# A change to a kernel

A Trainium2 kernel in Tile for eight cores. Each change is traced through the code before it is run; then its result is given, and at the end why.

## The inputs

From the reference program:

~~~python
D_MODEL = 1024
BATCH = 1
SEQ = 2048
DEPTH = 1
POOL_WIDTH = 256
POOL_GROUPS = 4
POOL_WINDOWS = (2, 4, 8, 16)
POOL_GROUP_DIM = POOL_WIDTH // POOL_GROUPS
HGRN_HEADS = 4
HGRN_DK = 64
HGRN_DV = 64
HGRN_WIDTH = HGRN_HEADS * HGRN_DV
HGRN_CHUNK = 64
MIN_F = 1e-20
CONV_WIDTH = 256
CONV_K = 3
DIFF_HEADS = 4
DIFF_DH = 64
DIFF_WIDTH = DIFF_HEADS * 2 * DIFF_DH
Q_BLOCK = 128
N_BRANCH = 4
EPS = 1e-6
NEG = -1e30
IN_SPLITS = (
    POOL_WIDTH, POOL_WIDTH,
    HGRN_HEADS * HGRN_DK, HGRN_HEADS * HGRN_DK, HGRN_WIDTH, HGRN_WIDTH,
    CONV_WIDTH, CONV_WIDTH, CONV_WIDTH, CONV_WIDTH,
    DIFF_WIDTH, DIFF_WIDTH, DIFF_WIDTH, DIFF_WIDTH,
    N_BRANCH * D_MODEL,
)
D_IN = sum(IN_SPLITS)
IN_OFFSETS = tuple(int(v) for v in np.cumsum(IN_SPLITS)[:-1])
kernel_name = "hybrid_pool_hgrn2_conv_diffattn_block"
_drawn_inputs = setup_float32
def setup_float32(seed: int = 0) -> dict:
    key = jax.random.key(0)
    ks = jax.random.split(key, 20)
    def nrm(k, shape, s):
        return jax.random.normal(k, shape, jnp.float32) * s
    D = D_MODEL
    return {
        "x": nrm(ks[0], (BATCH, SEQ, D), 1.0),
        "c": nrm(ks[1], (BATCH, D), 1.0),
        "w_ada": nrm(ks[2], (DEPTH, D, 3 * D), 0.5 * D ** -0.5),
        "b_ada": nrm(ks[3], (DEPTH, 3 * D), 0.02),
        "g_pre": 1.0 + nrm(ks[4], (DEPTH, D), 0.1),
        "g_post": 1.0 + nrm(ks[5], (DEPTH, D), 0.1),
        "w_in": nrm(ks[6], (DEPTH, D, D_IN), D ** -0.5),
        "pool_w": nrm(ks[7], (DEPTH, POOL_GROUPS, POOL_GROUP_DIM, POOL_GROUP_DIM), POOL_GROUP_DIM ** -0.5),
        "pool_scale": 1.0 + nrm(ks[8], (DEPTH, POOL_WIDTH), 0.1),
        "hgrn_lb": nrm(ks[9], (DEPTH, HGRN_HEADS * HGRN_DK), 1.0),
        "hgrn_norm": 1.0 + nrm(ks[10], (DEPTH, HGRN_DV), 0.1),
        "conv_w": nrm(ks[11], (DEPTH, CONV_K, CONV_WIDTH), CONV_K ** -0.5),
        "diff_lam": nrm(ks[12], (DEPTH, 4, DIFF_DH), 0.1),
        "diff_norm": 1.0 + nrm(ks[13], (DEPTH, 2 * DIFF_DH), 0.1),
        "w_merge_pool": nrm(ks[14], (DEPTH, POOL_WIDTH, D), POOL_WIDTH ** -0.5),
        "w_merge_hgrn": nrm(ks[15], (DEPTH, HGRN_WIDTH, D), HGRN_WIDTH ** -0.5),
        "w_merge_conv": nrm(ks[16], (DEPTH, CONV_WIDTH, D), CONV_WIDTH ** -0.5),
        "w_merge_diff": nrm(ks[17], (DEPTH, DIFF_WIDTH, D), DIFF_WIDTH ** -0.5),
        "w_out": nrm(ks[18], (DEPTH, D, D), D ** -0.5),
    }
def setup_float32(seed=0):
    import zlib
    import numpy as np
    out = dict(_drawn_inputs(seed))
    spreads = {}
    factors = {'pool_scale': 4.326, 'hgrn_norm': 3.684, 'diff_lam': 8.0, 'diff_norm': 4.211}
    for name, (base, spread) in spreads.items():
        noise = np.random.default_rng([zlib.crc32(name.encode()), seed]).standard_normal(out[name].shape)
        drawn = base * np.exp(spread * noise) if base else spread * noise
        out[name] = __import__('jax').numpy.asarray(drawn.astype(out[name].dtype))
    for name, factor in factors.items():
        out[name] = (out[name] * factor).astype(out[name].dtype)
    return out
def setup_inputs():
    return {k: jnp.asarray(v).astype(jnp.bfloat16) for k, v in setup_float32(0).items()}
~~~

## The kernel

This version passes the check below. Parts that the changes do not touch are left out, as marked.

~~~python
import contextlib
import numpy as np
import ml_dtypes
import concourse.bass as bass
from concourse import mybir
from concourse.kernels.custom_comms.mesh import (
    tile_mesh_allgather_device,
    tile_mesh_alltoall_device,
)
BF = mybir.dt.bfloat16
F32 = mybir.dt.float32
U8 = mybir.dt.uint8
AF = mybir.ActivationFunctionType
OP = mybir.AluOpType
# ... lines 15 to 18 left out
O_DQ, O_DK, O_DV, O_DG, O_MG = 2560, 3072, 3584, 4096, 4608
def input_shard_spec():
    eight = ("core_a", "core_b", "hbm")
    return {"w_ada": (None, None, eight), "b_ada": (None, eight)}
def _tables():
    s = np.arange(128)[:, None]
    t = np.arange(128)[None, :]
# ... lines 26 to 39 stand in the diff
        rows = slice(64 * (g % 2), 64 * (g % 2) + 64)
# ... lines 41 to 47 stand in the diff
    nc = tc.nc
    V, S, G, T, DMA = nc.vector, nc.scalar, nc.gpsimd, nc.tensor, nc.sync
    ET = mybir.EngineType
    out = outs[0]
    x = ins["x"][0]
    w_in = ins["w_in"][0]
# ... lines 54 to 57 left out
    pid = DMA.partition_id()
    pid_v = V.partition_id()
    def cols(lo, width):
        return w_in[:, lo : lo + width].rearrange("(k p) c -> p k c", p=128)
    def dcols(base, step, width):
        return w_in[:, bass.ds(step + base, width)].rearrange("(k p) c -> p k c", p=128)
    with contextlib.ExitStack() as stack:
        cst = stack.enter_context(tc.sbuf_pool(name="cst", bufs=1))
        big = stack.enter_context(tc.sbuf_pool(name="big", bufs=1))
        wrow = stack.enter_context(tc.sbuf_pool(name="wrow", bufs=3))
        tmp = stack.enter_context(tc.sbuf_pool(name="tmp", bufs=2))
        tm1 = stack.enter_context(tc.sbuf_pool(name="tm1", bufs=1))
        ptp = stack.enter_context(tc.sbuf_pool(name="ptp", bufs=3))
        p_g = stack.enter_context(tc.psum_pool(name="p_g", bufs=2))
        p_mm = stack.enter_context(tc.psum_pool(name="p_mm", bufs=1))
        p_s = stack.enter_context(tc.psum_pool(name="p_s", bufs=2))
        p_pv = stack.enter_context(tc.psum_pool(name="p_pv", bufs=1))
        p_ms = stack.enter_context(tc.psum_pool(name="p_ms", bufs=1))
        stack.enter_context(
            tc.manual_schedule(engines={ET.PE, ET.Activation, ET.DVE, ET.SP, ET.Pool})
        )
        def sync_dep(later, earlier):
            tc.add_manual_dep(
                later.ins, earlier.ins.name,
                mybir.DependencyInfo(mybir.DependencyClass.Sync, mybir.DependencyReason.DATA),
                reason="keep the exchange ahead on the queues",
            )
        def mm_tile(shape=(128, 512), dt=F32):
            return p_mm.tile(list(shape), dt, name="mm", tag="mm")
        def g_tile(shape=(128, 512), dt=F32):
            return p_g.tile(list(shape), dt, name="gt", tag="gt")
        def s_tile(shape=(128, 512), dt=F32):
            return p_s.tile(list(shape), dt, name="sp", tag="sp")
        def ms_tile(shape=(128, 512), dt=F32):
            return p_ms.tile(list(shape), dt, name="ms", tag="ms")
        early = tc.sbuf_pool(name="early", bufs=1)
        ear = early.__enter__()
        def wchunk(lo, n=512):
            t = wrow.tile([128, 8, 512], BF, name="wr", tag="wr")
            i = DMA.dma_start(out=t[:, :, 0:n], in_=cols(lo, n))
            return t, i
        NR = 28
        crow = ear.tile([16, 128], BF, name="crow")
# ... lines 101 to 112 stand in the diff
        xo = cst.tile([128, 2, 1024], BF, name="xo")
        DMA.dma_start(out=xo[:, 0], in_=x[bass.ds(pid * 128, 128), :])
        wd, _ = wchunk(O_DG)
        DMA.dma_start(out=xo[:, 1], in_=x[bass.ds(pid * 128 + 1024, 128), :])
        smr = ear.tile([16, 128], BF, name="smr")
# ... lines 118 to 120 left out
        DMA.dma_start(out=smr[0:2], in_=ins["pool_scale"][0].rearrange("(k p) -> k p", p=128))
        DMA.dma_start(out=smr[2:8], in_=ins["conv_w"][0].rearrange("t (k p) -> (t k) p", p=128))
        DMA.dma_start(out=smr[8:9], in_=ins["diff_norm"][0].unsqueeze(0))
        DMA.dma_start(
            out=smr[9:10].rearrange("a (k p) -> a k p", k=2),
            in_=ins["hgrn_norm"][0].unsqueeze(0).unsqueeze(0).to_broadcast([1, 2, 64]),
        )
        lam_in = cst.tile([128, 4, 64], BF, name="lam_in")
        DMA.dma_start(out=lam_in[:], in_=ins["diff_lam"][0].partition_broadcast(128))
        gpost = ear.tile([1, 1024], BF, name="gpost")
        DMA.dma_start(out=gpost[:], in_=ins["g_post"][0].unsqueeze(0))
        for q in range(2):
            r = slice(64 * q, 64 * q + 64)
            DMA.dma_start(out=pw[r, :, r], in_=ins["pool_w"][0, q::2].rearrange("j c d -> c j d"))
        mhalf = cst.tile([128, 8], F32, name="mhalf")
        G.memset(mhalf[:], -0.5)
        warm = cst.tile([128, 1], F32, name="warm")
        G.memset(warm[:], 1.0)
        G.tensor_tensor(warm[:], warm[:], mhalf[:, 0:1], OP.pow)
        def rpow(o, i):
            G.tensor_tensor(o, i, mhalf[:, 0 : o.shape[1]], OP.pow)
        ones_b = cst.tile([1, 128], BF, name="ones_b")
        V.memset(ones_b[:], 1.0)
        half_sel = cst.tile([128, 2], BF, name="half_sel")
# ... lines 145 to 151 stand in the diff
        cv = cst.tile([128, NR], F32, name="cv")
        V.tensor_copy(cv[:, 0:16], psv[:])
        cth = cst.tile([128, 8], F32, name="cth")
        S.activation(cth[:], cv[:, 0:8], AF.Tanh, scale=0.5)
        c2 = cst.tile([128, 8], BF, name="c2")
        V.scalar_tensor_tensor(c2[:], cth[:], 1.0, cv[:, 0:8], OP.add, OP.mult)
        psm = ms_tile((1, 384))
        for k in range(8):
            T.matmul(psm[:], c2[:, k : k + 1], wada[:, k, 0:384], start=(k == 0), stop=(k == 7))
# ... lines 161 to 166 left out
        HX = big.tile([128, 17, 8, 128], BF, name="HX", tag="hx")
        def row_scale(h):
            junk = ear.tile([128, 1024], BF, name="junk", tag="junk")
            S.activation(junk[:], xo[:, h], AF.Square, accum_out=ssx[:, h : h + 1])
            V.tensor_scalar(rsx[:, h : h + 1], ssx[:, h : h + 1], 1.0 / 1024, EPS, OP.mult, OP.add)
            rpow(rsx[:, h : h + 1], rsx[:, h : h + 1])
            V.tensor_scalar(xn[h][:], xo[:, h], rsx[:, h : h + 1], None, OP.mult)
        def row_send(h):
            ps = s_tile((128, 8, 128), BF)
            for k in range(8):
                T.transpose(ps[:, k], xn[h][:, 128 * k : 128 * k + 128], ident)
            i = V.tensor_copy(xs[h][:], ps[:])
            tile_mesh_allgather_device(
                tc, HX[:, 1 + 8 * h : 9 + 8 * h], xs[h][:], "R p k f -> S p R k f", replica_groups=GROUPS, stream=f"x{h}"
# ... lines 181 to 183 left out
        modi = V.scalar_tensor_tensor(modr[:], psm[:], 0.5, bada[:], OP.mult, OP.add)
        tile_mesh_allgather_device(
            tc, modg[:], modr[:], "R p f -> S p R f", replica_groups=GROUPS, stream="mod"
        )
        wg0, i = wchunk(O_MG)
# ... lines 189 to 197 stand in the diff
            (whg[:, :, 0:64], dcols(O_BQ, pair * 64, 64)),
            (whg[:, :, 64:128], dcols(O_BF, pair * 64, 64)),
            (wvi[:, :, 0:128], dcols(O_DV, pair * 128, 128)),
            (wvi[:, :, 128:160], dcols(O_BI, pid * 32, 32)),
        ):
            sync_dep(DMA.dma_start(out=dst, in_=src), x0)
        row_scale(1)
        mflat = modg[:].rearrange("p r f -> p (r f)")
        psd = ms_tile((128, 16))
        for k in range(16):
            T.matmul(psd[:, k : k + 1], mflat[:, 128 * k : 128 * k + 128], ones_b[:, 0:1], start=True, stop=True)
        shf = cst.tile([128, 8], F32, name="shf")
        V.tensor_copy(shf[:], psd[:, 0:8])
# ... lines 211 to 217 stand in the diff
            out=ramps[:], in_=t_ramps[bass.ds((pid + 7) // 8, 1), :, :].rearrange("a p k -> (a p) k")
# ... lines 219 to 225 stand in the diff
                    hr[:, k, h, 16:144], xs[h][:, k], sc1[:, k : k + 1], shf[:, k : k + 1], OP.mult, OP.add
                )
        V.memset(HX[:, 0, :, 112:128], 0.0)
        def modulate(h):
            for k in range(8):
                blkv = HX[:, 1 + 8 * h : 9 + 8 * h, k, :]
                if k in (2, 5):
                    S.activation(blkv, blkv, AF.Identity, scale=sc1[:, k : k + 1], bias=shf[:, k : k + 1])
                else:
                    V.tensor_scalar(blkv, blkv, sc1[:, k : k + 1], shf[:, k : k + 1], OP.mult, OP.add)
# ... lines 236 to 243 left out
        def channel_constants():
            psv2 = ms_tile((128, 16), BF)
            T.transpose(psv2[:], smr[:], ident[0:16, 0:16])
# ... lines 247 to 251 left out
            V.tensor_reduce(ls[:], lp[:], AX.X, OP.add)
            S.activation(ls[:], ls[:], AF.Exp)
            V.scalar_tensor_tensor(nlam[:], ls[:, 1:2], -0.2, ls[:, 0:1], OP.add, OP.subtract)
            V.tensor_tensor(gpr[:], mflat[:, 2048:3072], gpost[:], OP.mult)
            for c in range(2):
                pg = ms_tile()
                T.matmul(pg[:], ones_b[:], gpr[:, 512 * c : 512 * c + 512], start=True, stop=True)
                S.copy(gp[:, 512 * c : 512 * c + 512], pg[:])
        sg = {n: cst.tile([128, 4 if n == "d" else 2, 2, 128], BF, name=f"sg_{n}") for n in "abcd"}
        tht = [cst.tile([128, 2, 8, 128], BF, name=f"tht{b}") for b in range(4)]
        yp = cst.tile([128, 2, 2, 128], BF, name="yp")
        yc = cst.tile([128, 2, 2, 128], BF, name="yc")
        pooled = cst.tile([128, 2, 2, 128], BF, name="pooled")
        def row_mm(ps, w, m, halo):
            for k in range(8):
                T.matmul(
                    ps, w[:, k, 128 * m : 128 * m + 128],
                    hr[:, k, :, (0 if halo else 16) : 144],
# ... lines 270 to 274 left out
        def silu_gate(w, m, name, j):
            ps = g_tile((128, 2, 2, 128))
            for q in range(2):
                yield from row_mm(ps[:, q], w, m + q, False)
            th = tmp.tile([128, 2, 2, 128], BF, name="thg", tag="thg")
            S.activation(th[:], ps[:], AF.Tanh, scale=0.5)
            V.scalar_tensor_tensor(sg[name][:, j : j + 2], th[:], 1.0, ps[:], OP.add, OP.mult)
            charge(0.6)
        def mgate(w, b, m0):
            for q in range(2):
                ps = g_tile((128, 2, 2, 128))
                for j in range(2):
                    yield from row_mm(ps[:, j], w, 2 * q + j, False)
# ... lines 288 to 291 left out
        def pool_branch(w):
            for j in range(2):
# ... lines 294 to 299 left out
                for lev in range(4 if j else 2):
                    d = 1 << lev
                    nxt = tm1.tile([128, 2, 144], F32, name=f"pl{lev}", tag=f"pl{lev}")
                    lo = 2 * d - 1
# ... lines 304 to 306 left out
                for q in range(2):
                    rows = slice(64 * q, 64 * q + 64)
# ... lines 309 to 313 left out
                    rt = tmp.tile([128, 16], F32, name="rt", tag="rt")
# ... lines 315 to 322 left out
        def conv_branch(w1, w2):
            for j in range(2):
# ... lines 325 to 327 left out
                S.copy(cx[:], px[:])
                pc = g_tile((128, 2, 144))
                yield from row_mm(pc[:], w2, 2 + j, True)
# ... lines 331 to 334 left out
                V.scalar_tensor_tensor(y[:], z[:, :, 15:143], cv[:, 20 + j : 21 + j], y[:], OP.mult, OP.add)
                V.scalar_tensor_tensor(y[:], z[:, :, 16:144], cv[:, 22 + j : 23 + j], y[:], OP.mult, OP.add)
                pb = g_tile((128, 2, 128))
                yield from row_mm(pb[:], w2, j, False)
                y2 = tm1.tile([128, 2, 128], F32, name="cy2", tag="cy2")
                V.scalar_tensor_tensor(y2[:], pb[:], 0.5, y[:], OP.mult, OP.mult)
                V.tensor_tensor(yc[:, j], y2[:], sg["c"][:, j], OP.mult)
# ... lines 342 to 351 left out
        def gates():
            yield from silu_gate(wd, 0, "d", 0)
            yield from silu_gate(wd, 2, "d", 2)
            yield from mgate(wg0, 0, 0)
            yield "halo"
            prefetch()
            yield from mgate(chunks[0], 0, 4)
            prefetch()
            yield from pool_branch(chunks[1])
            yield from silu_gate(chunks[1], 2, "a", 0)
            prefetch()
            pool_out()
            yield from silu_gate(chunks[2], 0, "b", 0)
            prefetch()
            yield from silu_gate(chunks[4], 0, "c", 0)
            yield from conv_branch(chunks[2], chunks[3])
# ... lines 368 to 370 left out
            for n, (b, m0) in enumerate(((2, 0), (2, 4), (1, 0), (1, 4), (3, 0), (3, 4))):
                yield from mgate(chunks[5 + n], b, m0)
                prefetch()
        clock = {"pe": 0.0, "dve": 0.0}
        def charge(cost):
            clock["dve"] = max(clock["dve"], clock["pe"]) + cost
        gate = gates()
        def fill(n):
            for _ in range(n):
                if next(gate, "end") in ("halo", "end"):
                    return False
            return True
        fill(4)
        channel_constants()
        while fill(1):
            pass
        prefetch()
        modulate(0)
# ... lines 389 to 396 stand in the diff
        qksum = cst.tile([128, 4], F32, name="qksum")
        def proj_qk(c):
            ps = s_tile()
            for k in range(8):
                T.matmul(ps[:], wqk[:, k], hcol(k, 4 * c, 4), start=(k == 0), stop=(k == 7))
            S.copy(qa[0:64, 512 * c : 512 * c + 512], ps[0:64])
            V.tensor_copy(ka[0:64, 512 * c : 512 * c + 512], ps[64:128])
            sq = tmp.tile([128, 512], BF, name="sqk", tag="sqk")
            S.activation(sq[:], ps[:], AF.Square)
            return sq
        def norm_qk(c, sq):
            pn = ms_tile((2, 512))
            T.matmul(pn[:], half_sel[:], sq[:], start=True, stop=True)
            V.tensor_reduce(qksum[0:2, c : c + 1], pn[:], AX.X, OP.max)
        def proj_v(b2):
            ps = p_pv.tile([128, 2, 160], F32, name="vps", tag=f"pv{b2 % 2}")
            for b in range(2):
                for k in range(8):
                    T.matmul(
                        ps[:, b], HX[:, 1 + 2 * b2 + b, k, :], wvi[:, k], start=(k == 0), stop=(k == 7)
                    )
            S.copy(v1[:, 2 * b2 : 2 * b2 + 2, 0:128], ps[:, :, 0:128])
            V.tensor_copy(vi[:, 2 * b2 : 2 * b2 + 2], ps[:, :, 128:160])
        early.__exit__(None, None, None)
        hg_pool = tc.sbuf_pool(name="hgp", bufs=1, reuse_waits="tile")
        hgp = hg_pool.__enter__()
        qs = hgp.tile([128, 1024], BF, name="qs")
        ff = hgp.tile([128, 1024], F32, name="ff", tag="ffri")
        def proj_hg(c):
            ps = mm_tile()
            for k in range(8):
                T.matmul(ps[:], whg[:, k], hcol(k, 4 * c, 4), start=(k == 0), stop=(k == 7))
            th = tmp.tile([128, 512], F32, name="thh", tag="thh")
            S.activation(th[:], ps[:], AF.Tanh, scale=0.5)
            rows = slice(64 * (c // 2), 64 * (c // 2) + 64)
            cs = slice(512 * (c % 2), 512 * (c % 2) + 512)
            V.scalar_tensor_tensor(qs[rows, cs], th[0:64], 1.0, ps[0:64], OP.add, OP.mult)
            V.tensor_scalar(ff[rows, cs], th[64:128], 0.5, 0.5, OP.mult, OP.add)
# ... lines 435 to 444 left out
        for h in range(2):
            V.tensor_copy(
                hr[:, :, h, 0:16].unsqueeze(1), HX[:, bass.ds(pid_v + 8 * h, 1), :, 112:128]
            )
        V.memset(qa[64:65, :], 0.0)
# ... lines 450 to 453 left out
        def att_max(i):
            L = 128 * (i + 1)
            nch = (L + 511) // 512
            for c in range(nch):
                n = min(512, L - 512 * c)
                ps = s_tile()
                last = c == nch - 1
                T.matmul(
                    ps[:, 0:n], qa[0:64, 128 * i : 128 * i + 128], ka[0:64, 512 * c : 512 * c + n],
                    start=True, stop=not last,
                )
                if last:
                    T.matmul(ps[:, n - 128 : n], ident, neg, start=False, stop=True)
                V.tensor_reduce(mx[:, i, c : c + 1], ps[:, 0:n], AX.X, OP.max)
        def att_row(g):
            nm = tmp.tile([128, 4], BF, name="nm", tag="nm")
            V.tensor_reduce(nm[:], mx[:, 4 * g : 4 * g + 4, 0 : g + 1], AX.X, OP.max, negate=True)
            ps = ms_tile((1, 512))
            for b in range(4):
                T.matmul(ps[:, 128 * b : 128 * b + 128], nm[:, b : b + 1], ident, start=True, stop=True)
            S.copy(qa[64:65, 512 * g : 512 * g + 512], ps[:])
        def att_scores(g, kb):
            lo = max(0, 128 * kb - 512 * g)
            diag = kb >= 4 * g
            ps = s_tile()
            T.matmul(
                ps[:, lo:512], ka[:, 128 * kb : 128 * kb + 128], qa[:, 512 * g + lo : 512 * g + 512],
                start=True, stop=not diag,
            )
            if diag:
                T.matmul(ps[:, lo : lo + 128], ident, negt, start=False, stop=True)
            pt = ptp.tile([128, 512], BF, name="pt", tag="pt")
            S.activation(pt[:, lo:512], ps[:, lo:512], AF.Exp, scale=0.125)
            return pt
        def att():
            steps = [(g, kb) for g in range(4) for kb in range(4 * g + 4)]
            nxt = att_scores(*steps[0])
            for n, (g, kb) in enumerate(steps):
# ... lines 492 to 497 left out
                lo = max(0, 128 * kb - 512 * g)
                for b in range(lo // 128, 4):
                    T.matmul(
                        pv[b // 2][:, b % 2], pt[:, 128 * b : 128 * b + 128], v1[:, kb],
                        start=(kb == 0 and b % 2 == 0), stop=(kb == 4 * g + b), skip_group_check=True,
                    )
                if kb == 4 * g + 3:
                    rc = tmp.tile([128, 4], F32, name="rc", tag="rc")
                    for j in range(2):
                        V.reciprocal(rc[:, 2 * j : 2 * j + 2], pv[j][:, :, 128])
                        r = (4 * g + 2 * j) % 8
                        V.tensor_tensor(
                            ysend[g // 2][:, r : r + 2, 0:128],
                            pv[j][:, :, 0:128],
                            rc[:, 2 * j : 2 * j + 2].unsqueeze(2).to_broadcast([128, 2, 128]),
                            OP.mult,
                        )
# ... lines 515 to 532 stand in the diff
            V.tensor_scalar(kk[:], ff[:], -1.0, 1.0, OP.mult, OP.add)
            yield ("d", 0.6)
            V.tensor_scalar(ff[:], ff[:], 1e-20, None, OP.max)
            fw = hgp.tile([128, 1024], F32, name="fw", tag="fwst")
            yield ("p", 0.0, clock["dve"])
            S.copy(blk(fw, 2, 0, 1), blk(ff, 2, 0, 1))
            S.copy(blk(rv, 2, 0, 1), blk(ff, 2, 1, 2))
            yield ("d", 0.6)
            V.tensor_tensor(blk(fw, 2, 1, 2), blk(ff, 2, 1, 2), blk(ff, 2, 0, 1), OP.mult)
            u = hgp.tile([128, 1024], F32, name="u", tag="uds")
            yield ("w", 1.5)
            S.copy(blk(u, 4, 0, 2), blk(rv, 4, 0, 2))
            yield ("d", 0.4)
            V.tensor_scalar(blk(u, 4, 2, 4), blk(fw, 4, 2, 4), 1e-37, None, OP.max)
            ri = hgp.tile([128, 1024], F32, name="ri", tag="ffri")
# ... lines 548 to 551 left out
            q4 = hgp.tile([128, 1024], BF, name="q4")
            k4 = hgp.tile([128, 1024], BF, name="k4")
            yield ("d", 0.6)
            V.tensor_tensor(blk(q4, 4, 0, 2), blk(qs, 4, 0, 2), blk(ri, 4, 0, 2), OP.mult)
            yield ("d", 0.6)
            V.tensor_tensor(blk(q4, 4, 2, 4), blk(qs, 4, 2, 4), blk(u, 4, 2, 4), OP.mult)
            yield ("d", 0.6)
            V.tensor_tensor(blk(k4, 4, 0, 2), blk(kk, 4, 0, 2), blk(u, 4, 0, 2), OP.mult)
            yield ("d", 0.6)
            V.tensor_tensor(blk(k4, 4, 2, 4), blk(kk, 4, 2, 4), blk(ri, 4, 2, 4), OP.mult)
            def double(L):
                n = 2 * L
                yield ("d", 0.6)
                V.tensor_tensor(
                    blk(rv, n, 0, L), blk(rv, n, 0, L),
                    blk(fw, n, n - 1, n).to_broadcast([128, 1024 // n, L]), OP.mult,
                )
                yield ("d", 0.6)
                V.tensor_tensor(
                    blk(fw, n, L, n), blk(fw, n, L, n),
                    blk(fw, n, L - 1, L).to_broadcast([128, 1024 // n, L]), OP.mult,
                )
            def cross(L, m):
                n = 2 * L
                yield ("d", 0.6)
# ... lines 577 to 692 stand in the diff
                    T.transpose(pt2[:, b], ot[:, 128 * b : 128 * b + 128], ident[0:32, 0:32])
                r = (4 * g) % 8
                V.tensor_copy(ysend[g // 2][:, r : r + 4, 128:160], pt2[:])
        hg = hgrn()
        hg_next = [next(hg)]
        hold = [0.0]
        def pump():
            while hg_next[0] is not None:
                kind, cost = hg_next[0][:2]
                if kind == "d":
                    if clock["dve"] > clock["pe"] + 0.7:
                        return
                    clock["dve"] = max(clock["dve"], clock["pe"]) + cost
                elif kind == "w":
                    if clock["pe"] < hold[0]:
                        return
                elif kind == "q":
                    clock["dve"] = max(clock["dve"], clock["pe"] + 0.2) + cost
                else:
# ... lines 712 to 717 stand in the diff
        def step(us):
            clock["pe"] += us
            pump()
        sq2 = proj_qk(2)
# ... lines 722 to 730 left out
        V.tensor_copy(idf[:], ident[0:2, 0:2])
        step(2.6)
        proj_v(5)
        pq = ms_tile((1, 2))
        T.matmul(pq[:], qkm[:], idf[:], start=True, stop=True)
        qkr = cst.tile([1, 2], F32, name="qkr")
        V.tensor_copy(qkr[:], pq[:])
        V.tensor_tensor(qkr[:, 0:1], qkr[:, 0:1], qkr[:, 1:2], OP.mult)
        safe = cst.tile([1, 1], mybir.dt.int32, name="safe")
        V.tensor_scalar(safe[:], qkr[:, 0:1], 480.0 * 480.0, None, OP.is_le)
        step(2.6)
# ... lines 742 to 755 stand in the diff
            done = next(at, "end") == "end"
            step(0.53)
            if done:
# ... lines 759 to 785 stand in the diff
                for m in range(4):
                    col = 128 * (4 * m4 + m)
                    for k in range(n):
                        T.matmul(
                            ps[:, m], wm[:, wm_at[b] + k, col : col + 128], y[:, k],
                            start=(k == 0), stop=(k == n - 1),
                        )
                dst = mg[h][:, 4 * m4 : 4 * m4 + 4]
                gt = tht[b][:, h, 4 * m4 : 4 * m4 + 4]
                if first:
                    V.scalar_tensor_tensor(dst, gt, 1.0, ps[:], OP.add, OP.mult)
                else:
                    t = tmp.tile([128, 4, 128], BF, name="mt", tag="mt")
                    V.scalar_tensor_tensor(t[:], gt, 1.0, ps[:], OP.add, OP.mult)
                    V.tensor_tensor(dst, dst, t[:], OP.add)
                yield
# ... lines 802 to 812 stand in the diff
            sh = late.tile([128, 8, 32], F32, name="sh", tag="sh")
            V.tensor_tensor(sh[:], yr[h][:, :, 128:160], yr[h][:, :, 128:160], OP.mult)
            V.tensor_reduce(rs[:, 4:8], sh[:].rearrange("p (e a) v -> p e (a v)", a=2), AX.X, OP.add)
# ... lines 816 to 822 stand in the diff
                yr[h][:, :, 128:160].rearrange("p (e a) v -> p e a v", a=2),
                rs[:, 4:8].unsqueeze(2).unsqueeze(3).to_broadcast([128, 4, 2, 32]),
                OP.mult,
            )
            yield
            pst = ms_tile((128, 6, 128), BF)
            for j in range(6):
                T.transpose(pst[:, j], on[:, j], ident)
            V.scalar_tensor_tensor(yd[h][:], pst[:, 0:4], ngd[:], sg["d"][:, :, h], OP.mult, OP.mult)
# ... lines 832 to 861 stand in the diff
            for c in range(2):
                for m in range(8):
                    T.matmul(po[c][:], mg[h][:, m], wo[:, m, 512 * c : 512 * c + 512], start=(m == 0), stop=(m == 7))
                junk = late.tile([128, 512], BF, name="junk", tag="junk")
                S.activation(junk[:], po[c][:], AF.Square, accum_out=s2[:, c : c + 1])
            rr = late.tile([128, 1], F32, name="rr", tag="rr")
            V.tensor_tensor(rr[:], s2[:, 0:1], s2[:, 1:2], OP.add)
# ... lines 869 to 878 stand in the diff
                tc, ro[:, h], res[:], "R p f -> S p R f", replica_groups=GROUPS, stream=f"o{h}"
            )
            DMA.dma_start(
                out=out[0, 1024 * h : 1024 * h + 1024, :].rearrange("(r p) c -> p r c", p=128), in_=ro[:, h]
            )
~~~

## The check

Each version is built for the chip and then run in the instruction-level simulator with its race detector on. The run must end, and the outputs must be finite and agree with the reference within bounds. A version can fail by a data race, a semaphore race, a deadlock, NaN or inf, wrong values, a read of memory that it has not written, or a refusal by the build. The simulator fills memory that was never written with NaN and refuses most reads of bytes that still belong to an earlier tile. Tile gives a tile its slot at its first write; tiles of one tag take their slots in the order in which the code first writes them, while other ready work may be reordered; a deadlock over slots is found when the kernel is built.

## Change 1, to the kernel above

~~~diff
--- before.py
+++ after.py
@@ -26,14 +26,12 @@
     m4 = ((s // 4 == t // 4) & (s <= t)).astype(np.uint8)
     m8 = ((s // 8 == t // 8) & (s % 8 < 4) & (t % 8 >= 4)).astype(np.uint8)
     m16 = ((s // 16 == t // 16) & (s % 16 < 8) & (t % 16 >= 8)).astype(np.uint8)
-    masks = np.stack([m4, m8, m16], 1)
+    m32 = ((s // 32 == t // 32) & (s % 32 < 16) & (t % 32 >= 16)).astype(np.uint8)
+    masks = np.stack([m4, m8, m16, m32], 1)
     bf = ml_dtypes.bfloat16
     neg = np.where(t > s, -1e30, 0.0).astype(bf)
     negt = np.where(s > t, -1e30, 0.0).astype(bf)
     ident = np.eye(128).astype(bf)
-    own = np.zeros((128, 8, 32), bf)
-    for n in range(8):
-        own[16 * n : 16 * n + 16, n, :] = 1
     winv = np.zeros((128, 2), np.float32)
     ramp = np.zeros((2, 128, 2, 16), np.float32)
     for g, w in enumerate((2, 4, 8, 16)):
@@ -41,7 +39,7 @@
         winv[rows, g // 2] = 1.0 / w
         ramp[0, rows, g // 2, :] = 1.0 / np.minimum(np.arange(16) + 1, w)
         ramp[1, rows, g // 2, :] = 1.0 / w
-    table = np.concatenate([ident, neg, negt, own.reshape(128, 256)], 1)
+    table = np.concatenate([ident, neg, negt], 1)
     ramps = np.concatenate([np.broadcast_to(winv, (2, 128, 2)), ramp.reshape(2, 128, 32)], 2)
     return masks, table, np.ascontiguousarray(ramps)
 def kernel(tc, ins, outs):
@@ -101,12 +99,11 @@
         S.dma_start(out=crow[0:8], in_=ins["c"][0].rearrange("(k p) -> k p", p=128))
         wada = wrow.tile([128, 8, 512], BF, name="wr", tag="wr")
         DMA.dma_start(out=wada[:, :, 0:384], in_=ins["w_ada"][0].rearrange("(k p) c -> p k c", p=128))
-        table = cst.tile([128, 640], BF, name="table")
+        table = cst.tile([128, 384], BF, name="table")
         S.dma_start(out=table[:], in_=t_table[:, :])
         ident = table[:, 0:128]
         neg = table[:, 128:256]
         negt = table[:, 256:384]
-        own = table[:, 384:640].rearrange("p (n v) -> p n v", n=8)
         S.dma_start(out=crow[8:16], in_=ins["g_pre"][0].rearrange("(k p) -> k p", p=128))
         bada = ear.tile([1, 384], BF, name="bada")
         S.dma_start(out=bada[:], in_=ins["b_ada"][0].unsqueeze(0))
@@ -145,7 +142,7 @@
         V.memset(half_sel[:], 0.0)
         V.memset(half_sel[0:64, 0:1], 1.0)
         V.memset(half_sel[64:128, 1:2], 1.0)
-        v1 = cst.tile([128, 16, 129], BF, name="v1")
+        v1 = cst.tile([128, 16, 129], BF, name="v1", tag="v1")
         V.memset(v1[:, :, 128:129], 1.0)
         psv = ms_tile((128, 16), BF)
         T.transpose(psv[:], crow[:], ident[0:16, 0:16])
@@ -189,9 +186,9 @@
         sync_dep(i, modi)
         x0 = row_send(0)
         pair = pid // 2
-        wqk = cst.tile([128, 8, 128], BF, name="wqk")
-        whg = cst.tile([128, 8, 128], BF, name="whg")
-        wvi = cst.tile([128, 8, 160], BF, name="wvi")
+        wqk = cst.tile([128, 8, 128], BF, name="wqk", tag="wqk")
+        whg = cst.tile([128, 8, 128], BF, name="whg", tag="whg")
+        wvi = cst.tile([128, 8, 160], BF, name="wvi", tag="wvi")
         for dst, src in (
             (wqk[:, :, 0:64], dcols(O_DQ, pid * 64, 64)),
             (wqk[:, :, 64:128], dcols(O_DK, pid * 64, 64)),
@@ -211,7 +208,7 @@
         sc1 = cst.tile([128, 8], F32, name="sc1")
         V.scalar_tensor_tensor(sc1[:], psd[:, 8:16], 1.0, cv[:, 8:16], OP.add, OP.mult)
         x1 = row_send(1)
-        masks = cst.tile([128, 3, 128], U8, name="masks")
+        masks = cst.tile([128, 4, 128], U8, name="masks")
         sync_dep(DMA.dma_start(out=masks[:], in_=t_masks[:, :, :]), x1)
         ramps = cst.tile([128, 34], F32, name="ramps")
         DMA.dma_start(
@@ -219,7 +216,7 @@
         )
         winv = ramps[:, 0:2]
         ramp = ramps[:, 2:34].rearrange("p (k t) -> p k t", k=2)
-        hr = cst.tile([128, 8, 2, 144], BF, name="hr")
+        hr = cst.tile([128, 8, 2, 144], BF, name="hr", tag="hr")
         for k in range(8):
             for h in range(2):
                 V.tensor_scalar(
@@ -389,8 +386,8 @@
         early_open = True
         def hcol(k, blk, n):
             return HX[:, 1 + blk : 1 + blk + n, k, :]
-        qa = cst.tile([65, 2048], BF, name="qa")
-        ka = cst.tile([65, 2048], BF, name="ka")
+        qa = cst.tile([65, 2048], BF, name="qa", tag="qa")
+        ka = cst.tile([65, 2048], BF, name="ka", tag="ka")
         V.memset(ka[64:65, :], 1.0)
         vi = cst.tile([128, 16, 32], BF, name="vi")
         mx = cst.tile([128, 16, 4], F32, name="mx")
@@ -515,18 +512,13 @@
                     charge(1.1)
         A = hgp.tile([128, 16, 128], BF, name="A")
         G.memset(A[:], 0.0)
-        sst = hgp.tile([128, 65, 32], BF, name="sst")
+        sst = hgp.tile([128, 8, 32], BF, name="sst")
         rv = hgp.tile([128, 1024], F32, name="rv")
         def blk(t, n, a, b):
             return t[:].rearrange("p (m n) -> p m n", n=n)[:, :, a:b]
         G.memset(blk(rv, 2, 1, 2), 1.0)
         V.memset(sst[0:64, 0], 0.0)
-        vx = [hgp.tile([128, 8, 8, 32], BF, name=f"vx{h}") for h in range(2)]
-        def spread(h):
-            for b in range(8):
-                G.tensor_tensor(
-                    vx[h][:, b], vi[:, 8 * h + b].unsqueeze(1).to_broadcast([128, 8, 32]), own, OP.mult
-                )
+        dec = hgp.tile([64, 32, 16], F32, name="dec")
         def hgrn():
             kk = hgp.tile([128, 1024], BF, name="kk")
             yield ("d", 0.6)
@@ -577,116 +569,102 @@
                 V.tensor_tensor(blk(m, n, 0, L), blk(kk, n, 0, L), blk(rv, n, 0, L), OP.mult)
                 yield ("d", 0.6)
                 V.tensor_tensor(blk(m, n, L, n), blk(qs, n, L, n), blk(fw, n, L, n), OP.mult)
+            freed = [0.0, 0.0]
             def score(g, lev, lt, rt, dep):
                 rows = slice(64 * (g // 2), 64 * (g // 2) + 64)
-                yield ("p", 0.3, max(dep, freed[g % 2]))
+                L = 2 << lev
+                yield ("p", 0.3 if lev < 4 else 0.2, max(dep, freed[g % 2]))
                 ps = mm_tile() if g % 2 else ms_tile()
+                psv = ps[:].rearrange("p (b t) -> p b t", b=4)
                 for b in range(4):
-                    cs = slice(512 * (g % 2) + 128 * b, 512 * (g % 2) + 128 * b + 128)
-                    T.matmul(ps[:, 128 * b : 128 * b + 128], lt[rows, cs], rt[rows, cs], start=True, stop=True)
-                pend = ps
-                yield ("q", 0.6)
-                V.copy_predicated(
-                    A[:, 4 * g : 4 * g + 4],
-                    masks[:, lev].unsqueeze(1).to_broadcast([128, 4, 128]),
-                    pend[:].rearrange("p (b t) -> p b t", b=4),
-                )
-                freed[g % 2] = clock["dve"]
-            freed = [0.0, 0.0]
+                    c0 = 512 * (g % 2) + 128 * b
+                    if lev < 4:
+                        T.matmul(psv[:, b], lt[rows, c0 : c0 + 128], rt[rows, c0 : c0 + 128], start=True, stop=True)
+                        continue
+                    for lo in range(0, 128, 2 * L):
+                        T.matmul(
+                            psv[lo : lo + L, b, lo + L : lo + 2 * L],
+                            lt[rows, c0 + lo : c0 + lo + L], rt[rows, c0 + lo + L : c0 + lo + 2 * L],
+                            start=True, stop=True,
+                        )
+                if lev < 4:
+                    yield ("q", 0.6)
+                    V.copy_predicated(
+                        A[:, 4 * g : 4 * g + 4], masks[:, lev].unsqueeze(1).to_broadcast([128, 4, 128]), psv
+                    )
+                    freed[g % 2] = clock["dve"]
+                else:
+                    for lo in range(0, 128, 2 * L):
+                        S.copy(
+                            A[lo : lo + L, 4 * g : 4 * g + 4, lo + L : lo + 2 * L],
+                            psv[lo : lo + L, :, lo + L : lo + 2 * L],
+                        )
+                    freed[g % 2] = clock["pe"] + 0.8
             def scores(lev, lt, rt):
                 dep = clock["dve"]
                 for g in range(4):
                     yield from score(g, lev, lt, rt, dep)
-            x8 = hgp.tile([128, 1024], BF, name="x8")
-            x16 = hgp.tile([128, 1024], BF, name="x16")
+            xl = [hgp.tile([128, 1024], BF, name=f"x{n}") for n in range(5)]
             qin = hgp.tile([128, 1024], BF, name="qin")
             kout = hgp.tile([128, 1024], BF, name="kout")
-            def chain(L, m):
-                yield from double(L)
-                yield from cross(2 * L, m)
-            def ends():
-                yield from double(8)
-                yield ("d", 1.14)
-                V.tensor_tensor(kout[:], kk[:], rv[:], OP.mult)
-                marks["kout"] = clock["dve"]
-                yield ("d", 1.14)
-                V.tensor_tensor(qin[:], qs[:], fw[:], OP.mult)
-            marks = {}
-            yield from chain(2, x8)
-            yield from scores(0, k4, q4)
-            yield from chain(4, x16)
-            yield from scores(1, x8, x8)
-            yield from ends()
-            dec = hgp.tile([128, 128], F32, name="dec")
-            for src in range(2):
-                for dst in range(2):
-                    G.tensor_copy(
-                        dec[64 * dst : 64 * dst + 64, 64 * src : 64 * src + 64],
-                        fw[64 * src : 64 * src + 64].rearrange("p (m n) -> p m n", n=16)[:, :, 15],
-                    )
-            G.memset(dec[:, 0:1], 0.0)
-            yield ("p", 0.9, max(marks["kout"], freed[0]))
+            prev = (k4, q4)
+            for n in range(5):
+                yield from double(2 << n)
+                yield from cross(4 << n, xl[n])
+                yield from scores(n, *prev)
+                prev = (xl[n], xl[n])
+            yield from double(64)
+            yield ("d", 1.14)
+            V.tensor_tensor(kout[:], kk[:], rv[:], OP.mult)
+            koutt = clock["dve"]
+            yield ("d", 1.14)
+            V.tensor_tensor(qin[:], qs[:], fw[:], OP.mult)
+            for half in range(2):
+                G.tensor_copy(
+                    dec[:, :, 8 * half : 8 * half + 8],
+                    fw[64 * half : 64 * half + 64]
+                    .rearrange("p (m n) -> p m n", n=128)[:, :, 127]
+                    .unsqueeze(1).to_broadcast([64, 32, 8]),
+                )
+            G.memset(dec[:, :, 0:1], 0.0)
+            yield from scores(5, *prev)
+            yield ("p", 0.9, max(koutt, freed[0]))
             psk = ms_tile((128, 8, 128), BF)
             for b in range(8):
                 T.transpose(psk[:, b], kout[:, 128 * b : 128 * b + 128], ident)
             kot = hgp.tile([128, 8, 128], BF, name="kot")
             S.copy(kot[:], psk[:])
-            kott = clock["pe"] + 2.0
-            for g in range(2):
-                yield from score(g, 2, x16, x16, 0.0)
-            ds = hgp.tile([128, 16, 128], F32, name="ds", tag="uds")
-            for h in range(2):
-                for b4 in range(2):
-                    n = 2 * h + b4
-                    yield ("p", 0.6, max(kott, freed[n % 2]))
-                    ps = mm_tile((128, 4, 8, 16)) if n % 2 else ms_tile((128, 4, 8, 16))
-                    for b in range(4):
-                        blkn = 4 * b4 + b
-                        for vh in range(2):
-                            T.matmul(
-                                ps[64 * vh : 64 * vh + 64, b],
-                                kot[:, blkn, 64 * h : 64 * h + 64],
-                                vx[h][:, blkn, :, 16 * vh : 16 * vh + 16],
-                                start=True, stop=True,
-                            )
-                    n0 = 64 * h + 32 * b4
-                    S.copy(ds[:, :, n0 : n0 + 32], ps[:].rearrange("p b n v -> p v (b n)"))
-                    freed[n % 2] = clock["pe"] + 1.2
-            dst = clock["pe"] + 1.2
-            for g in range(2, 4):
-                yield from score(g, 2, x16, x16, 0.0)
-            yield ("p", 0.0, dst)
-            st = hgp.tile([128, 16, 128], BF, name="st", tag="fwst")
-            for v in range(16):
-                yield ("d", 0.32)
-                V.tensor_tensor_scan(st[:, v], dec[:], ds[:, v], 0.0, OP.mult, OP.add)
-            scanned = clock["dve"]
-            for vh in range(2):
-                vr = slice(64 * vh, 64 * vh + 64)
-                vc = slice(16 * vh, 16 * vh + 16)
-                yield ("d", 0.6)
-                V.tensor_copy(sst[0:64, 1:65, vc], st[vr, :, 0:64].rearrange("p v n -> p n v"))
-                yield ("p", 0.0, scanned)
-                S.copy(sst[64:128, 0:64, vc], st[vr, :, 63:127].rearrange("p v n -> p n v"))
-            ready = max(clock["pe"] + 1.2, clock["dve"])
+            yield ("p", 0.9, max(clock["pe"] + 1.6, freed[1]))
+            ps = mm_tile((64, 16, 32))
+            for n in range(16):
+                T.matmul(
+                    ps[:, n], kot[:, n % 8, 64 * (n // 8) : 64 * (n // 8) + 64], vi[:, n], start=True, stop=True
+                )
+            ds = hgp.tile([64, 32, 16], F32, name="ds")
+            S.copy(ds[:], ps[:].rearrange("p n v -> p v n"))
+            yield ("p", 0.0, clock["pe"] + 0.8)
+            st = hgp.tile([64, 32, 16], BF, name="st")
+            yield ("d", 1.2)
+            V.tensor_tensor_scan(
+                st[:].rearrange("p v n -> p (v n)"), dec[:].rearrange("p v n -> p (v n)"),
+                ds[:].rearrange("p v n -> p (v n)"), 0.0, OP.mult, OP.add,
+            )
+            yield ("d", 0.35)
+            V.tensor_copy(sst[0:64, 1:8], st[:, :, 0:7].rearrange("p v n -> p n v"))
+            yield ("d", 0.35)
+            V.tensor_copy(sst[64:128], st[:, :, 7:15].rearrange("p v n -> p n v"))
+            ready = clock["dve"]
             for g in range(4):
                 rows = slice(64 * (g // 2), 64 * (g // 2) + 64)
-                yield ("p", 1.5, ready)
-                po = mm_tile((32, 512))
+                yield ("p", 0.6, ready)
+                po = mm_tile((32, 4, 128))
                 for b in range(4):
-                    T.matmul(
-                        po[:, 128 * b : 128 * b + 128], vi[:, 4 * g + b], A[:, 4 * g + b],
-                        start=(b == 0), stop=False, skip_group_check=True,
-                    )
-                for n in range(32):
-                    nn = 32 * (g % 2) + n
-                    T.matmul(
-                        po[:, 16 * n : 16 * n + 16], sst[rows, nn], qin[rows, 16 * nn : 16 * nn + 16],
-                        start=False, stop=True, skip_group_check=True,
-                    )
+                    nn = (4 * g + b) % 8
+                    T.matmul(po[:, b], vi[:, 4 * g + b], A[:, 4 * g + b], start=True, stop=False)
+                    T.matmul(po[:, b], sst[rows, nn], qin[rows, 128 * nn : 128 * nn + 128], start=False, stop=True)
                 ot = tmp.tile([32, 512], BF, name="ot", tag="ot")
-                S.activation(ot[:], po[:], AF.Copy, scale=0.5)
-                ready = clock["pe"] + 1.3
+                S.activation(ot[:], po[:].rearrange("p b t -> p (b t)"), AF.Copy, scale=0.5)
+                ready = clock["pe"] + 0.9
                 yield ("p", 0.3, ready)
                 pt2 = ms_tile((128, 4, 32), BF)
                 for b in range(4):
@@ -712,6 +690,7 @@
                     if clock["pe"] < hg_next[0][2] + 0.5:
                         return
                     clock["pe"] += cost
+                print("HG", round(clock["pe"],2), round(clock["dve"],2), hg_next[0])
                 hg_next[0] = next(hg, None)
                 if hg_next[0] is not None and hg_next[0][0] == "w":
                     hold[0] = clock["pe"] + hg_next[0][1]
@@ -742,14 +721,22 @@
         for b2 in range(6, 8):
             proj_v(b2)
             step(2.6)
-        spread(0)
-        spread(1)
         is_safe = nc.values_load(safe[:], engines=(ET.PE, ET.Activation, ET.DVE), min_val=0, max_val=1)
         with tc.If(is_safe == 0, preferred_fallthrough_block=False):
             for g in range(4):
                 for i in range(4 * g, 4 * g + 4):
                     att_max(i)
                 att_row(g)
+        wm = big.tile([128, 10, 1024], BF, name="wm", tag="hx")
+        names = ("w_merge_pool", "w_merge_hgrn", "w_merge_conv", "w_merge_diff")
+        wm_at = (0, 2, 4, 6)
+        def load_merge(b):
+            n = ins[names[b]].shape[1] // 128
+            DMA.dma_start(
+                out=wm[:, wm_at[b] : wm_at[b] + n], in_=ins[names[b]][0].rearrange("(k p) d -> p k d", p=128)
+            )
+        for b in (0, 2, 1, 3):
+            load_merge(b)
         at = att()
         while True:
             pump()
@@ -759,27 +746,18 @@
                 break
             if fill(1):
                 clock["pe"] += 0.52
+        print("HG attdone", clock)
         while hg_next[0] is not None:
             pump()
-            fill(1)
+            print("HG fill", fill(1), clock["pe"])
             clock["pe"] += 0.52
         for h in range(2):
             tile_mesh_alltoall_device(tc, yr[h][:], ysend[h][:], replica_groups=GROUPS, stream=f"y{h}")
         hg_pool.__exit__(None, None, None)
         late = stack.enter_context(tc.sbuf_pool(name="late", bufs=1, reuse_waits="tile"))
-        wm = late.tile([128, 10, 1024], BF, name="wm")
         wo = late.tile([128, 8, 1024], BF, name="wo")
-        names = ("w_merge_pool", "w_merge_hgrn", "w_merge_conv", "w_merge_diff")
-        wm_at = (0, 2, 4, 6)
-        def load_merge(b):
-            n = ins[names[b]].shape[1] // 128
-            S.dma_start(
-                out=wm[:, wm_at[b] : wm_at[b] + n], in_=ins[names[b]][0].rearrange("(k p) d -> p k d", p=128)
-            )
-        for b in (0, 2, 1, 3):
-            load_merge(b)
-        S.dma_start(out=wo[:], in_=ins["w_out"][0].rearrange("(k p) d -> p k d", p=128))
-        mg = [late.tile([128, 8, 128], BF, name=f"mg{h}") for h in range(2)]
+        DMA.dma_start(out=wo[:], in_=ins["w_out"][0].rearrange("(k p) d -> p k d", p=128))
+        mg = [cst.tile([128, 8, 128], BF, name=f"mg{h}", tag=("wqk", "whg")[h]) for h in range(2)]
         def merge(b, y, n, h, first):
             for m4 in range(2):
                 ps = mm_tile((128, 4, 128)) if m4 else s_tile((128, 4, 128))
@@ -802,11 +780,11 @@
         yd = [late.tile([128, 4, 128], BF, name=f"yd{h}") for h in range(2)]
         yh = [late.tile([128, 2, 128], BF, name=f"yh{h}") for h in range(2)]
         def receive(h):
-            od = late.tile([128, 4, 128], F32, name="od", tag="od")
+            od = cst.tile([128, 4, 128], F32, name="od", tag="qa")
             V.scalar_tensor_tensor(
                 od[:], yr[h][:, 1:8:2, 0:128], nlam[:], yr[h][:, 0:8:2, 0:128], OP.mult, OP.add
             )
-            sq = late.tile([128, 4, 128], F32, name="sq", tag="sq")
+            sq = cst.tile([128, 4, 128], F32, name="sq", tag="ka")
             V.tensor_tensor(sq[:], od[:], od[:], OP.mult)
             rs = late.tile([128, 8], F32, name="rs", tag="rs")
             V.tensor_reduce(rs[:, 0:4], sq[:], AX.X, OP.add)
@@ -816,7 +794,7 @@
             V.tensor_scalar(rs[:, 0:4], rs[:, 0:4], 1.0 / 128, EPS, OP.mult, OP.add)
             V.tensor_scalar(rs[:, 4:8], rs[:, 4:8], 1.0 / 64, EPS, OP.mult, OP.add)
             rpow(rs[:], rs[:])
-            on = late.tile([128, 6, 128], BF, name="on", tag="on")
+            on = cst.tile([128, 6, 128], BF, name="on", tag=("wvi", "v1")[h])
             V.tensor_tensor(on[:, 0:4], od[:], rs[:, 0:4].unsqueeze(2).to_broadcast([128, 4, 128]), OP.mult)
             V.tensor_tensor(
                 on[:, 4:6].rearrange("p a (b c d) -> p (a b) c d", b=2, c=2),
@@ -832,30 +810,33 @@
             V.scalar_tensor_tensor(yh[h][:], pst[:, 4:6], ngh[:], sg["b"][:, :, h], OP.mult, OP.mult)
         def tail_steps():
             rcv = [receive(0), receive(1)]
-            for b, y in ((0, yp), (2, yc)):
-                for h in range(2):
-                    yield from merge(b, y[:, :, h], 2, h, b == 0)
+            for _ in range(4):
+                yield
             for h in range(2):
                 next(rcv[h])
-                yield
+                yield from merge(0, yp[:, :, h], 2, h, True)
             for h in range(2):
+                yield from merge(2, yc[:, :, h], 2, h, False)
                 next(rcv[h], None)
-                yield
             for h in range(2):
                 yield from merge(1, yh[h], 2, h, False)
             yield "last"
             for h in range(2):
                 yield from merge(3, yd[h], 4, h, False)
         ts = tail_steps()
+        left = 0
         while True:
             more = fill(2)
+            left += 2
             if next(ts, "last") == "last" or not more:
                 break
+        print("tail: more", more, left)
         while fill(1):
-            pass
+            left += 1
+        print("tail: left", left)
         for _ in ts:
             pass
-        ro = big.tile([128, 2, 8, 1024], BF, name="ro", tag="hx")
+        ro = late.tile([128, 2, 8, 1024], BF, name="ro")
         for h in range(2):
             po = [s_tile(), g_tile()]
             s2 = late.tile([128, 2], F32, name="s2", tag="s2")
@@ -869,10 +850,10 @@
             V.tensor_scalar(rr[:], rr[:], 0.25 / 1024, EPS, OP.mult, OP.add)
             rpow(rr[:], rr[:])
             V.tensor_scalar(rr[:], rr[:], 0.5, None, OP.mult)
-            res = late.tile([128, 1024], BF, name=f"res{h}", tag=("od", "sq")[h])
+            res = cst.tile([128, 1024], BF, name=f"res{h}", tag=("qa", "ka")[h])
             for c in range(2):
                 cs = slice(512 * c, 512 * c + 512)
-                t = late.tile([128, 512], F32, name="ft", tag="ft")
+                t = cst.tile([128, 512], F32, name="ft", tag="v1")
                 V.scalar_tensor_tensor(t[:], po[c][:], rr[:], gp[:, cs], OP.mult, OP.mult)
                 V.tensor_tensor(res[:, cs], t[:], xo[:, h, cs], OP.add)
             tile_mesh_allgather_device(
~~~

### Trace

1. Diff in order.
- `masks` gains `m32`; `own` leaves the table (640 to 384 columns).
- `v1`, `wqk`, `whg`, `wvi`, `hr`, `qa`, `ka` get tags.
- `sst` shrinks to [128,8,32]; `vx`/`spread` go; `dec` is now [64,32,16].
- `score` gets narrow matmuls and ScalarE copies for lev 4 and 5; `xl[0..4]` replaces `x8`/`x16`; blocks are 128 tokens; one scan replaces 16.
- Prints are added.
- `wm` moves to `big` tag "hx", before attention, loaded on SP; `wo` loads on SP; `ro` moves to `late`.
- `mg`, `od`, `sq`, `on`, `res`, `ft` move to tagged `cst` slots.
- `tail_steps` is reordered.

2. Tables. `ident`, `neg`, `negt` use columns 0:384, the new width. `masks` [128,4,128] matches the four-array stack. The declarations of `t_masks` and `t_table` are left out. Printed uses of `own` are all removed together with `spread`.

3. Levels. `score` has L = 2<<lev. Trip n=0: `double(2)`, `cross(4, xl[0])`, `scores(0, k4, q4)` with m4. Trip n=2: `double(8)`, `cross(16, xl[2])`, `scores(2)` on xl[1], built by `cross(8)`, mask m16, L=8: agrees. Trip n=4: `cross(64, xl[4])`, `scores(4)` on xl[3], built by `cross(32)`, L=32. Then `scores(5)` takes xl[4], L=64. Each `xl` is written in both halves of every block before it is read. m32 is level 3 with L=16, so the masks number exactly four.

4. Are unwritten PSUM bytes read at lev 4 and 5? For L=32, lo is 0 and 64: each matmul writes `psv[lo:lo+32, b, lo+32:lo+64]` for b=0..3, and `S.copy` reads exactly that rectangle. For L=64, lo=0: partitions 0:64, columns 64:128, likewise. Output partitions start at 0 or 64, legal column tiles; K is 64 rows at 0 or 64. Every matmul is its own start/stop pair, so the bank-wide bit clear that the Trainium skill (PSUM page) gives for a `first_mm` loses no partial sum; data are not cleared. All writers in one tile share `rows`, hence one row tile.

5. Does A hold those rectangles correctly? `G.memset(A[:], 0.0)` covers everything; predicated copies write masked places for lev 0..3; levels 4 and 5 fill disjoint upper rectangles. Together the six levels cover every s<=t of a 128 block once. Overlapping V and S accesses to A are ordered by Tile's dependencies in program order.

6. Decay after `double(64)`: n=128; `rv` first half is multiplied by fw at 127 while fw still covers only the second half, then fw is extended. Hence `kout` carries the decay to block end and `qin` the decay from block start. Products may underflow to zero, which is finite.

7. `dec`: source `[:, :, 127]` is [64,8], broadcast to [64,32,8], written to columns 0:8 and 8:16. Column 0 is then zeroed, which resets the flattened scan at each v, because element 16v multiplies the previous state by 0. The GpSimd copy from partitions 64:128 to 0:64 crosses partitions. No rule given forbids it, and `dec[64 * dst ...]` from `fw[64 * src ...]` in the passing kernel had that operand form. Writer V and reader G are ordered by Tile.

8. `ds`: 16 matmuls, each 32 fp32 columns: 2048 bytes, one bank. `kot[:, n % 8, 64*(n//8):...]` is block n with half n//8, and `vi[:, n]` matches. All 64x16x32 outputs are written before `S.copy`. Scan output st[n] is the state after block n.

9. Is `sst` fully written? Rows 0:64: entry 0 by memset, 1:8 from st 0:7. Rows 64:128: entries 0:8 from st 7:15, the states before blocks 8..15. Readers use nn=(4g+b)%8 with rows from g//2: g=0 gives 0..3, g=2 gives 0..3 on the upper rows (blocks 8..11), g=3 gives 4..7. Correct.

10. Output accumulation: for each b, start=True then start=False close in the same columns before the next start. Clearing bits afterwards leaves earlier data intact. K=128 followed by K=64 at row 64 shares array rows, so these are not two independent row tiles; in-order matmuls finish in issue order by the TensorE page.

11. Can a `yield` hold a PSUM slot while other code wants it? Between matmuls and the V read lies only `("q", 0.6)`, and `pump` never returns on "q". In `hgrn` the other PSUM tiles have writer and reader in one stretch. No slot cycle arises there.

12. `wm` over HX: 20480 bytes in a 34816-byte slot. Its DMA waits for HX's readers: `modulate`, `proj_qk`, `proj_hg`, `proj_v`, the halo copy into `hr`. The printed ones precede it, and attention and gates read `qa`, `ka`, `v1`, `hr`. A few lines around there are left out. Later SP prefetches queue behind it, and HX readers need no later prefetch.

13. Shared `cst` slots: mg 2048 in wqk 2048; od and res 2048 in qa 4096; on 1536 in wvi 2560 and v1 4128; ft 2048 in v1. First writes: qa then od0, od1, res0; v1 then on1, ft. Each earlier tile's last reader is emitted before the next first write. `od` is finished before `receive` yields, so od1 blocks nothing.

14. Space. hgp falls: 2048+4096+4096+512+4096+2048+2048+4096+4096+4096+10240+4096+2048+2048+1024 = 50688 bytes, against 55872 before. `late` has wo 16384 + ro 32768 + yd 2048 + yh 1024 + sh 1024 + junk 1024 plus small tiles, about 54400: below the old hgp peak at the same stack level. `cst` loses 512 and gains 128 for table and masks, and takes 1536 for no new slot. It fits.

15. Could a peer write `ro` over live hgp bytes? A peer reaches stream "o" only after receiving both y streams, and each core sends y after its last hgrn output enters `ysend`. hgp reads are then finished, apart from Tile's own ready signals. Ordered.

16. Could `merge` read `tht` before it is written? Merge 2 begins at iteration 9 instead of 5, later than before; merge 1 stays at 13, merge 3 after the drain. The yield spacing in `row_mm` is left out, but the hgrn schedule carries more V cost (about 38 against 28), so more fills precede the tail. `yd`/`yh` are completed by the second `next(rcv[h], None)` before merge 1. `mg` starts with merge 0, first=True.

17. Weighing: nothing printed fails. The prints have no effect on instructions. The riskiest access is the partial read at lev 4, closed by `psv[lo : lo + L, b, lo + L : lo + 2 * L]` naming the same bytes as the copy. Residual doubt lies in left-out HX readers and gate counts. A pass is expected.

Verdict before the run: it passes the check (chance of passing: 79 in 100).

### Result

The version passed the check.

## Why change 1 passed

A near version deadlocked:

~~~text
concourse.bass_interp.DeadlockException: Deadlock detected!
Tile mm_2167 (needed by I-2168, InstMatmult from kernel.py::765) is waiting for a slot of tag 'mm' (without tag= or offset=, a tile's tag is its name) of pool 'p_mm' (bufs=1); all of that tag's slots are held by mm_2145.
Tile on_2132 (needed by I-2133, InstTensorTensor from kernel.py::796) is waiting for a slot of tag 'wvi' of pool 'cst' (bufs=1); all of that tag's slots are held by on_2097.
If the tiles on a line above must be live at the same time, raise bufs= for their tag or give some of them another tag.
[cut]
~~~

From that version to this one:

~~~diff
--- before.py
+++ after.py
@@ -691,4 +691,5 @@
                         return
                     clock["pe"] += cost
+                print("HG", round(clock["pe"],2), round(clock["dve"],2), hg_next[0])
                 hg_next[0] = next(hg, None)
                 if hg_next[0] is not None and hg_next[0][0] == "w":
@@ -746,7 +747,8 @@
             if fill(1):
                 clock["pe"] += 0.52
+        print("HG attdone", clock)
         while hg_next[0] is not None:
             pump()
-            fill(1)
+            print("HG fill", fill(1), clock["pe"])
             clock["pe"] += 0.52
         for h in range(2):
@@ -793,5 +795,5 @@
             V.tensor_scalar(rs[:, 4:8], rs[:, 4:8], 1.0 / 64, EPS, OP.mult, OP.add)
             rpow(rs[:], rs[:])
-            on = cst.tile([128, 6, 128], BF, name="on", tag="wvi")
+            on = cst.tile([128, 6, 128], BF, name="on", tag=("wvi", "v1")[h])
             V.tensor_tensor(on[:, 0:4], od[:], rs[:, 0:4].unsqueeze(2).to_broadcast([128, 4, 128]), OP.mult)
             V.tensor_tensor(
~~~

The place that could most easily have broken is the overlap of two `on` tiles. In `tail_steps`, `next(rcv[1])` makes VectorE write `on` for h=1. The PE transposes that release `on` for h=0 come only after `merge(2, yc[:, :, 0], 2, 0, False)`, at `next(rcv[h], None)`.

The near version gave both tiles `tag="wvi"` in a `bufs=1` pool. There `on_2132` waited for `on_2097`, and VectorE stopped with it. The product read that frees `mm_2145` (likely the m4=1 tile of `merge(0, …)` for h=1) stood later on VectorE. `mm_2167` (likely the m4=1 tile of the next merge) stopped PE ahead of the transposes of `on_2097`. That closes the cycle.

`tag=("wvi", "v1")[h]` gives each its own slot. The former owners, `wvi` and `v1`, have their last printed readers in `proj_v` and attention, and `ft` comes after the transposes.

The rule is in the code and the message: under `manual_schedule`, a one-slot tag's holder must be released without needing anything queued behind the waiting write.

The kernel before the change also had one `on` slot. No `merge` stood between the second `on` write and the first transposes there, only gate fills, whose evacuation is partly left out.

On a chip. No chip run of this version is shown, and a pass in the simulator leaves that open.

The trace in hindsight. The forecast was right. Step 13 holds the deciding fact: it lists "on 1536 in wvi 2560 and v1 4128" and closes last readers. It asks about `od1` but not why the two `on` tiles need different slots, so the nearest risk is closed only in passing. Step 17 puts the main risk on level 4 instead.

Step 16 is false in "about 38 against 28". The printed "d" and "q" costs sum to 31.58 after and 26.4 before, so the gap is 5.18, not 10; the left-out lines are common to both. The larger V cost still points to more fills before the tail, though the printed code does not let them be counted.

Steps 2, 12 and 16 rested partly on left-out declarations, HX readers and gate yields; the pass settles these for the checker.

To carry over. When tiles move into shared one-slot tags and a generator's steps are interleaved with other work, check for each pair of tiles on a tag whether the first one's last reader is issued behind anything that waits for the second one's write.
